# A change to a kernel

A Trainium2 kernel in Tile. Each change is traced through the code before it is run; then its result is given, and at the end why.

## The inputs

From the reference program:

~~~python
D_MODEL = 1024
BATCH = 1
SEQ = 2048
DEPTH = 1
D_MIX = 2 * D_MODEL
D_MLSTM = D_MIX // 2
NH_MLSTM = 8
DH_MLSTM = D_MLSTM // NH_MLSTM
MLSTM_CHUNK = 128
D_LRU = D_MIX - D_MLSTM
NB_LRU = 8
BS_LRU = D_LRU // NB_LRU
LRU_C = 8.0
CONV_W = 4
N_EXPERTS = 32
N_GROUPS = 8
EXPERTS_PER_GROUP = N_EXPERTS // N_GROUPS
TOP_K = 2
D_FF = D_MODEL // 2
MOE_BLOCK = 128
DEEPNORM_ALPHA = (2 * DEPTH) ** 0.25
DEEPNORM_BETA = (8 * DEPTH) ** -0.25
LN_EPS = 1e-5
N_IN = 4 * D_MLSTM + 2 * NH_MLSTM + 2 * D_LRU
IN_SPLITS = (2 * D_MLSTM, 3 * D_MLSTM, 4 * D_MLSTM, 4 * D_MLSTM + NH_MLSTM,
             4 * D_MLSTM + 2 * NH_MLSTM, 4 * D_MLSTM + 2 * NH_MLSTM + D_LRU)
kernel_name = "hymba_mlstm_rglru_deepnorm_grouped_moe"
~~~

The reference program's inputs, by name, type and shape:

~~~text
x: float32 [1, 2048, 1024]
c: float32 [1, 1024]
w_ada: float32 [1, 1024, 6144]
b_ada: float32 [1, 6144]
w_in: float32 [1, 1024, 6160]
b_in: float32 [1, 6160]
w_conv_m: float32 [1, 4, 2048]
b_conv_m: float32 [1, 2048]
mh_norm_g: float32 [1, 1024]
w_conv_r: float32 [1, 4, 1024]
b_conv_r: float32 [1, 1024]
w_a: float32 [1, 8, 128, 128]
b_a: float32 [1, 1024]
w_x: float32 [1, 8, 128, 128]
b_x: float32 [1, 1024]
lru_lambda: float32 [1, 1024]
lru_norm_g: float32 [1, 1024]
w_out: float32 [1, 2048, 1024]
w_router: float32 [1024, 32]
b_router: float32 [32]
w_gate: float32 [1, 32, 1024, 512]
w_up: float32 [1, 32, 1024, 512]
w_down: float32 [1, 32, 512, 1024]
ln_g: float32 [1, 2, 1024]
ln_b: float32 [1, 2, 1024]
~~~

## The kernel

This version passes the check below. Parts that the changes do not touch are left out, as marked.

~~~python
import math
import concourse.bass as bass
import concourse.tile as tile
from concourse import mybir
from concourse.masks import make_identity
F32 = mybir.dt.float32
F32R = mybir.dt.float32r
I32 = mybir.dt.int32
AF = mybir.ActivationFunctionType
ALU = mybir.AluOpType
PSUM = bass.MemoryType.PSUM
DRAM = bass.MemoryType.DRAM
P = 128
D = 1024
S = 2048
KD = D // P
NT = S // P
CH = 512
NCHUNK = S // CH
JC = CH // P
NH = 8
EPS = 1e-5
ALPHA = 2.0 ** 0.25
NE = 32
DFF = 512
BIG = 1e30
LROW = S // P * NE
# ... lines 28 to 37 left out
    def at(self, d, f):
        self.pieces.setdefault(self.n + d, []).append(f)
# ... lines 40 to 52 left out
def mixer_phase(tc, A, cn, ps, slots, y_dram, rows_dram, dec_dram, mods_dram, early):
    nc = tc.nc
    ident = cn["ident"]
# ... lines 56 to 63 left out
    with es:
        kp = es.enter_context(tc.tile_pool(name="kp", bufs=1, reuse_waits="tile"))
        sp = es.enter_context(tc.tile_pool(name="sp", bufs=4, reuse_waits="tile"))
        xp = es.enter_context(tc.tile_pool(name="xp", bufs=4, reuse_waits="tile"))
        tp = es.enter_context(tc.tile_pool(name="tp", bufs=1, reuse_waits="tile"))
        right = es.enter_context(contextlib.ExitStack())
        up = right.enter_context(tc.tile_pool(name="up", bufs=2, side="right", reuse_waits="tile"))
        wp = right.enter_context(tc.tile_pool(name="wp", bufs=5, side="right", reuse_waits="tile"))
        top = es.enter_context(contextlib.ExitStack())
        lp = top.enter_context(tc.tile_pool(name="lp", bufs=1, reuse_waits="tile"))
        rp = top.enter_context(tc.tile_pool(name="rp", bufs=2, reuse_waits="tile"))
        def mm(*a, **k):
            tc.keep_in_program_order(nc.tensor.matmul(*a, **k))
        def tpose(o, i, idn=ident):
            tc.keep_in_program_order(nc.tensor.transpose(o, i, idn))
        def X(shape=(P, D)):
            return xp.tile(list(shape), F32, tag="x", name="x")
        def T(tag, bufs=1, shape=(P, CH), dt=F32):
            pool = lp if tag in ("wab", "xc", "g", "l1", "l2", "l3", "l4", "l5") else tp
            return pool.tile(list(shape), dt, tag=tag, name=tag, bufs=bufs)
# ... lines 84 to 86 left out
            return ps.tile([P, CH], F32, tag="tr", name="tr", bufs=2)
# ... lines 88 to 110 left out
        def stats(x, keep=lambda op: op):
# ... lines 112 to 120 left out
        def stats_s(x, step, s=None):
# ... lines 122 to 127 left out
            nmu, rs, _, st = s
# ... lines 129 to 136 left out
        def norm(x, s, keep=lambda op: op):
# ... lines 138 to 175 left out
        def log1p_exp_neg_abs(x, z, p, w, keep=lambda op: op):
# ... lines 177 to 245 left out
        LRU, HEAD = (4112, 5136), (0, 1024, 2048, 3072)
        order = [(LRU, 0), (LRU, 1), (HEAD, 0)] + [u for n in range(1, NH - 1) for u in ((HEAD, n), (LRU, n + 1))]
        order.append((HEAD, NH - 1))
        seq = [base + n * P for half in range(2) for bases, n in order for base in bases]
        wq = {}
        wstate = {"next": 0, "free": 5}
        def raw_w(i):
            raw = rp.tile([P, KD, P], F32, tag="raw", name="raw")
            return raw, nc.sync.dma_start(raw, w_in[:, seq[i]:seq[i] + P].rearrange("(k p) n -> p k n", p=P))
        def split_w(i, raw, keep=lambda op: op, eng=nc.vector):
            wh = wp.tile([P, KD, P], F32R, tag="wh", name="wh")
            wl = wp.tile([P, KD, P], F32R, tag="wl", name="wl")
            keep(nc.scalar.activation(wh, raw, AF.Copy))
            keep(eng.tensor_sub(wl, raw, wh.bitcast(F32)))
            wq[i] = (wh, wl)
            wstate["next"] += 1
            wstate["free"] -= 1
        def load_w():
            while wstate["free"] > 0 and wstate["next"] < len(seq):
                split_w(wstate["next"], raw_w(wstate["next"])[0])
        def passes(wh, wl, uh, ul):
            return ((wh, ul), (wh, uh), (wl, uh)) if wl else ((wh, ul), (wh, uh))
        def proj(wh, wl, c, m=P):
            p = done.pop((id(wh), c), None)
            if p is not None:
                return p
            p = pacc()
            ab = passes(wh, wl, *uT[c])
            for k in range(KD):
                for n, (a, b) in enumerate(ab):
                    mm(p[:m], a[:, k, :], b[:, k, :], start=(k + n == 0), stop=(k == KD - 1 and n == len(ab) - 1))
                if k in (1, 3, 5):
                    slots.within((k + 1) // 2)
# ... lines 279 to 286 stand in the diff
                slots.end()
        def gates(c):
            p = proj(ifw, None, c, 104)
            ift = T("kw", 1)[0:104]
            nc.scalar.activation(ift, p[0:104], AF.Identity, bias=bif)
            cc_ = colsC[c % 2]
            r = {}
            def g1():
                t = ptr().rearrange("p (j n) -> p j n", n=P)
                for j in range(JC):
                    tpose(t[:, j, 0:104], ift[:, j * P:(j + 1) * P], ident[:104, :104])
# ... lines 298 to 306 left out
            def g2():
                pb = ptr()[:, 480:480 + JC * NH].rearrange("p (j n) -> p j n", n=NH)
                mm(pb, tri, r["lf"], start=True, stop=True)
                ab = sp.tile([P, JC, 40], F32, tag="ab", name="ab", bufs=1)
                nc.vector.tensor_copy(ab[:, :, 8:40], bc(pb[:, :, None, :], [P, JC, 4, NH]))
                nc.vector.tensor_sub(ab[:, :, 0:8], r["i"], ab[:, :, 32:40])
                nc.vector.tensor_copy(cc_[:, :, 0:8], ab[:, :, 0:8])
                r["ab"] = ab
            def g3():
                t = ptr()
                for j in range(JC):
                    tpose(t[0:40, j * P:(j + 1) * P], r["ab"][:, j, :])
# ... lines 319 to 324 left out
                for j in range(JC):
# ... lines 326 to 328 left out
                    nxt = mp[:, j + 1:j + 2] if j < JC - 1 else gcar
# ... lines 330 to 368 left out
        def head(h, c, W):
# ... lines 370 to 377 left out
            for nm in ("q", "k"):
# ... lines 379 to 384 left out
                th = T("th", 1)
# ... lines 386 to 448 left out
            def p3():
                for pr in range(JC // 2):
                    nm_ = ps.tile([P, 2, 130], F32, tag="pair", name="pair", bufs=2)
                    for jj in range(2):
                        j = 2 * pr + jj
                        js = slice(j * P, (j + 1) * P)
                        first = (c == 0 and j == 0)
# ... lines 456 to 474 left out
            def p4():
                t = ptr()
                for j in range(JC):
                    tpose(t[:, j * P:(j + 1) * P], hn[:, j * P:(j + 1) * P])
                y = T("y", 2)
                nc.vector.scalar_tensor_tensor(y, o, 1.0, t, ALU.add, ALU.mult)
                nc.sync.dma_start(y_dram[c][h], y)
            at(0, p1)
            at(0.5 if last else 1, p2)
            at(1 if last else 2, p3)
            at(2 if last else 4, p4)
            end_slot()
        def lru(b, c, W):
# ... lines 488 to 491 left out
            xc = conv(xx, w(0), w(1), w(2), w(3), colB[:, 64 + b:65 + b], "xc")
# ... lines 493 to 495 left out
            g = T("g", 2)
            nc.scalar.activation(g, p, AF.Identity, bias=colB[:, 40 + b:41 + b])
            g2 = T("l4", 1)
            nc.scalar.activation(g2, g, AF.Square)
            nc.gpsimd.tensor_scalar(g2, g2, GC1, GC0, ALU.mult, ALU.add)
            nc.vector.tensor_mul(g2, g2, g)
# ... lines 502 to 507 stand in the diff
                nc.sync.dma_start(raw[:, 1, :], A["w_x"][0, b])
                wh, wl = (T("wab", 2, (P, 2, P), F32R) for _ in range(2))
                nc.scalar.activation(wh, raw, AF.Copy)
                nc.gpsimd.tensor_sub(wl, raw, wh.bitcast(F32))
# ... lines 512 to 525 stand in the diff
                nc.scalar.activation(thi, pi_, AF.Tanh, scale=0.5, bias=hbg[:, 8 + b:9 + b])
                t = T("l3", 1)
                nc.scalar.activation(t, thr, AF.Tanh, scale=sp2[:, b:b + 1], bias=sp2[:, b:b + 1])
                nc.scalar.activation(thr, thr, AF.Exp, scale=sp4[:, b:b + 1], bias=sp4[:, b:b + 1])
                nc.vector.scalar_tensor_tensor(t, thr, 1.0, t, ALU.add, ALU.mult)
                nc.gpsimd.tensor_scalar(thr, t, -1.0, 1.0, ALU.mult, ALU.add)
                nc.vector.scalar_tensor_tensor(t, t, 2.0, t, ALU.subtract, ALU.mult)
                nc.scalar.activation(t, t, AF.Sqrt, scale=-0.25, bias=tiny)
                nc.vector.scalar_tensor_tensor(thi, thi, 1.0, xc, ALU.add, ALU.mult)
# ... lines 535 to 538 left out
            hn = T("hn", 1)
            def q2():
                t1 = ptr()
                for j in range(JC):
                    tpose(t1[:, j * P:(j + 1) * P], g[:, j * P:(j + 1) * P])
# ... lines 544 to 548 left out
                nc.vector.tensor_mul(hn.rearrange("p (j e) -> p j e", e=P), t1.rearrange("p (j e) -> p j e", e=P),
                                     bc(ss[:, :, None], [P, JC, P]))
            def q3():
                t2 = ptr()
                for j in range(JC):
                    tpose(t2[:, j * P:(j + 1) * P], hn[:, j * P:(j + 1) * P])
# ... lines 555 to 561 stand in the diff
            acc = X()
            was = {}
            def load(k):
                if k < KD:
                    was[k] = X()
                    nc.sync.dma_start(was[k], A["w_ada"][0, k * P:(k + 1) * P, (2 + i) * D:(3 + i) * D])
            def step(k):
                load(k + 2)
                wa = was.pop(k)
                if k == 0:
                    op = nc.vector.tensor_scalar(acc, wa, cc[:, 0:1], None, ALU.mult)
                else:
                    op = nc.vector.scalar_tensor_tensor(acc, wa, cc[:, k:k + 1], acc, ALU.mult, ALU.add)
                tc.keep_in_program_order(op)
            def row():
                row = X()[0:1]
                nc.sync.dma_start(row, A["b_ada"][:, (2 + i) * D:(3 + i) * D])
                for q in range(2):
                    p = pacc()
                    mm(p[0:1], ones[:, 0:1], acc[:, q * CH:(q + 1) * CH], start=True, stop=True)
                    nc.vector.tensor_add(row[:, q * CH:(q + 1) * CH], row[:, q * CH:(q + 1) * CH], p[0:1])
                if i == 2:
                    nc.vector.tensor_scalar(row, row, 1.0, None, ALU.add)
                nc.sync.dma_start(mods_dram[i:i + 1], row)
            load(0)
            load(1)
            for k in range(KD):
                at(k, lambda k=k: step(k))
            at(KD, row)
        sh1 = kp.tile([P, KD], F32, name="sh1")
        sc1 = kp.tile([P, KD], F32, name="sc1")
        def load_ada(g):
            wa = up.tile([P, KD, CH], F32, tag="uh" if g % 2 else "ul", name="wa")
            for k in range(KD):
                src = A["w_ada"][0, k * P:(k + 1) * P, 0:2 * D].rearrange("p (s n) -> p s n", s=2)
# ... lines 597 to 599 left out
        def ada_sums(g, wa):
            a = T("cvq", 2)
            def step(k):
                if k == 0:
                    pin(nc.vector.tensor_scalar(a, wa[:, k, :], cc[:, k:k + 1], None, ALU.mult))
                else:
                    pin(nc.vector.scalar_tensor_tensor(a, wa[:, k, :], cc[:, k:k + 1], a, ALU.mult, ALU.add))
            return a, [lambda k=k: step(k) for k in range(KD)]
        def ada_cols(g, a):
# ... lines 609 to 613 left out
            ks = slice(2 * g, 2 * g + 2)
# ... lines 615 to 617 left out
        def parts(c, ks, todo):
            uh, ul = uT[c]
            for (wh, wl), m, p in todo:
                for k in ks:
                    ab = passes(wh, wl, uh, ul)
                    for n, (a, b) in enumerate(ab):
                        mm(p[:m], a[:, k, :], b[:, k, :], start=(k + n == 0), stop=(k == KD - 1 and n == len(ab) - 1))
        def bank(tag, n):
            return ps.tile([P, CH], F32, tag=tag, name="acc", bufs=n)
        def raw_pinned(i):
            raw, op = raw_w(i)
# ... lines 629 to 633 left out
        raws = [raw_pinned(0), raw_pinned(1)]
# ... lines 635 to 658 left out
        first = [((ifw, None), 104, bank("sc", 1))] + [(wq[i], P, bank("acc", 3)) for i in range(2)]
# ... lines 660 to 666 left out
        raws = [raw_pinned(2), raw_pinned(3)]
# ... lines 668 to 670 left out
        for g in range(4):
            ks = (2 * g, 2 * g + 1)
# ... lines 673 to 714 left out
        for (wh, _), _, p in first + second:
# ... lines 716 to 735 left out
        for half in range(2):
            cs = (2 * half, 2 * half + 1)
# ... lines 738 to 790 left out
def out_phase(tc, A, cn, ps, slots, y_dram, mods_dram, z_dram, u2_dram, lists, ring):
    nc = tc.nc
    ident, ones, tri, expm, gcol = (cn[k] for k in ("ident", "ones", "tri", "mhalf", "gcol"))
    from contextlib import ExitStack
    with ExitStack() as es:
        woh = [None] * 16
        wol = [None] * 16
        def pool(name, bufs=1, side=None):
            return es.enter_context(tc.tile_pool(name=name, bufs=bufs, side=side, reuse_waits="tile"))
# ... lines 800 to 809 left out
        def mm(*a, **k):
            tc.keep_in_program_order(nc.tensor.matmul(*a, **k))
        def tpose(o, i, idn=ident):
            tc.keep_in_program_order(nc.tensor.transpose(o, i, idn))
        order = list(range(15, -1, -1))
# ... lines 815 to 868 left out
        raws = {order[0]: load_wo(order[0], X0)}
        with ExitStack() as first:
            yq = first.enter_context(tc.tile_pool(name="yq", bufs=1, reuse_waits="tile"))
# ... lines 872 to 901 left out
        tp = pool("tp2", 2)
        sp = pool("sp2", 2)
# ... lines 904 to 911 left out
        for nm, src in (("g1", mods_dram[0:1]), ("lg", A["ln_g"][0, 0:1]), ("lb", A["ln_b"][0, 0:1]),
                        ("sc2", mods_dram[2:3]), ("sh2", mods_dram[1:2])):
            rowt[nm] = kp.tile([P, D], F32, name="row_" + nm)
            nc.sync.dma_start(rowt[nm], src.to_broadcast([P, D]))
        for m, h, lo in late:
# ... lines 917 to 926 left out
        nc.gpsimd.iota(it8, pattern=[[1, 8]], base=-OFF, channel_multiplier=0, allow_small_or_imprecise_dtypes=True)
        nc.gpsimd.iota(it32, pattern=[[1, NE]], base=-OFF, channel_multiplier=0, allow_small_or_imprecise_dtypes=True)
        macc = kp.tile([P, NE], F32, name="macc")
        nc.gpsimd.memset(macc, OFF / NE - 1.0 / P)
        src = kp.tile([P, NT, 2, 2], F32, name="src")
        nc.gpsimd.iota(src[:, :, :, 0], pattern=[[P, NT], [0, 2]], base=-S, channel_multiplier=1,
                       allow_small_or_imprecise_dtypes=True)
# ... lines 934 to 945 left out
        def project(t):
# ... lines 947 to 954 left out
            for n in range(2):
                ns = slice(n * CH, (n + 1) * CH)
# ... lines 957 to 959 left out
            nc.vector.scalar_tensor_tensor(x, x, mv[:, 0:1], rowt["lg"], ALU.subtract, ALU.mult)
            nc.vector.scalar_tensor_tensor(x, x, rs, rowt["lb"], ALU.mult, ALU.add)
# ... lines 962 to 973 left out
        def route1(t, u, r):
            uT = tp.tile([P, KD, P], F32, tag="u2T", name="u2T", bufs=2)
            for q in range(2):
                pt = ps.tile([P, CH], F32, tag="tr", name="tr", bufs=2)
                for k in range(4):
                    kk = 4 * q + k
# ... lines 980 to 982 left out
        def route2(t, r):
            pr = ps.tile([P, 2, 130], F32, tag="pair", name="rt", bufs=2).rearrange("p a b -> p (a b)")
            aff = sp.tile([P, NE], F32, tag="aff", name="aff")
            def part(k):
# ... lines 987 to 991 left out
        def route3(t, r):
# ... lines 993 to 998 left out
            hi = sp.tile([P, 16], F32, tag="hi", name="hi")
            lo = sp.tile([P, 16], F32, tag="lo", name="lo")
            nc.vector.tensor_max(hi, v[:, :, 0], v[:, :, 1])
            nc.vector.tensor_tensor(lo, v[:, :, 0], v[:, :, 1], ALU.min)
            h2 = hi.rearrange("p (g a) -> p g a", a=2)
# ... lines 1004 to 1012 left out
            def first(vals, n, it, tag, m=None, op=ALU.is_equal):
# ... lines 1014 to 1017 left out
                nc.vector.scalar_tensor_tensor(c, vals, m, it, ALU.is_ge, ALU.mult)
# ... lines 1019 to 1021 left out
            others = first(gs, 8, it8, "g", op=ALU.not_equal)
            sel4 = sel.rearrange("p (g e) -> p g e", e=4)
            nc.vector.scalar_tensor_tensor(sel4, bc(others[:, :, None], [P, 8, 4]), -BIG, sel4, ALU.mult, ALU.add)
            places = sp.tile([P, 2], F32, tag="places", name="places")
            o1 = first(sel, NE, it32, "1", places[:, 0:1])
            nc.vector.scalar_tensor_tensor(sel, o1, -3.0 * BIG, sel, ALU.mult, ALU.add)
            o2 = first(sel, NE, it32, "2", places[:, 1:2])
            M = sp.tile([P, NE], F32, tag="M", name="M")
            nc.vector.tensor_add(M, o1, o2)
            r["M"], r["o"], r["i"] = M, (o1, o2), places
            gt = sp.tile([P, 2], F32, tag="gt", name="gt")
            tmp = sp.tile([P, NE], F32, tag="tmp", name="tmp")
# ... lines 1034 to 1038 left out
            nc.vector.tensor_scalar(src[:, t, :, 1], gt, den, None, ALU.mult)
        def route4(t, r):
            rk = r["pr"][:, 192:192 + NE]
            mm(rk, tri, r["M"], start=True, stop=False)
            mm(rk, ones, macc, start=False, stop=True)
            q = sp.tile([P, 2], F32, tag="q", name="q")
            for j, o in enumerate(r["o"]):
                tmp = sp.tile([P, NE], F32, tag="tmp", name="tmp")
                nc.vector.scalar_tensor_tensor(tmp, rk, 1.0, o, ALU.mult, ALU.mult, accum_out=q[:, j:j + 1])
# ... lines 1048 to 1060 stand in the diff
                    in_=src[:, t, j, :], in_offset=None)
        for ls in lists:
            nc.sync.dma_start(ls.rearrange("(p f) c -> p (f c)", p=P), zero)
        nc.sync.dma_start(z_dram[S:S + P, :], zero)
        for t in range(NT):
            if t + 1 < NT:
                load_y(t + 1)
            project(t)
        slots.drain()
        pc = ps.tile([P, 2, 130], F32, tag="pair", name="rt", bufs=2).rearrange("p a b -> p (a b)")
        mm(pc[:, 0:NE], ones, macc, start=True, stop=True)
        nc.vector.tensor_scalar(cn["cnt"], pc[:, 0:NE], 1.0 - OFF * P / NE, None, ALU.add)
def moe_phase(tc, A, cn, u2_dram, lists, z_dram, mods_dram, out, nstat=4):
    nc = tc.nc
    ident, cnt = cn["ident"], cn["cnt"]
    SPL, LATE = 15, 9
    RAW, AHEAD = 39 - 2 * SPL, SPL - 12
    NZ = 6
    order = [4 * (i % 8) + i // 8 for i in range(NE)]
    from contextlib import ExitStack
    with ExitStack() as es:
        tp = es.enter_context(tc.tile_pool(name="tp3", bufs=1, reuse_waits="tile"))
        sp = es.enter_context(tc.tile_pool(name="sp3", bufs=1, reuse_waits="tile"))
        wp = es.enter_context(tc.tile_pool(name="wp3", bufs=SPL, reuse_waits="tile"))
        ps = es.enter_context(tc.tile_pool(name="ps3", bufs=3, space=PSUM, reuse_waits="tile"))
        keep = tc.keep_in_program_order
        def mm(*a, **k):
            keep(nc.tensor.matmul(*a, **k))
        def tpose(o, i, idn=ident):
            keep(nc.tensor.transpose(o, i, idn))
        def copy(o, i, scale=1.0):
# ... lines 1092 to 1105 stand in the diff
                    op = queue.dma_start(t.rearrange("p (k f) -> p k f", f=DFF), src.rearrange("(k p) f -> p k f", p=P))
                else:
# ... lines 1108 to 1165 stand in the diff
                for k in range(4):
                    kk = 4 * q + k
                    tpose(pt[:, k * P:(k + 1) * P], xg[:, kk * P:(kk + 1) * P])
                pts[q] = pt.rearrange("p (k t) -> p k t", t=P)
            def out(q):
# ... lines 1171 to 1177 stand in the diff
            step(1)
            out(0)
# ... lines 1180 to 1192 stand in the diff
                keep(nc.vector.tensor_mul(th[:, qs[q]], th[:, qs[q]], pu[q][:, 0:DFF // 2]))
            def hid_t(q):
                for k in range(qs[q].start, qs[q].stop, P):
                    tpose(pth[:, k:k + P], th[:, k:k + P])
# ... lines 1197 to 1203 stand in the diff
                        mm(pd[n], a[:, ks], b[:, n * CH:(n + 1) * CH], start=(k == 0 and b is dh and a is hh),
                           stop=(k == 3 and a is hl))
            th = tp.tile([P, DFF], F32, tag="th", name="th")
            hh = tp.tile([P, DFF], F32R, tag="hh", name="hh")
            hl = tp.tile([P, DFF], F32R, tag="hl", name="hl")
            if first:
                high(e, *range(AHEAD, 9))
                low(e, *range(AHEAD, 8))
            tags = (("gu", 2), ("gu", 2), ("gui", 1)) if first else (("gui", 1), ("tr", 3), ("tr", 3))
            pg, *pu = (lambda: [ps.tile([P, CH], F32, tag=t, name="pgu", bufs=n) for t, n in tags])()
            for ks in (range(4), range(4, KD)):
                for n in range(3):
                    ffn(pg, 0, slice(0, DFF), n, ks)
            keep(nc.scalar.activation(th, pg, AF.Silu))
            if first:
                high(e, 9, 10, 11)
                low(e, *range(8, LATE))
            for q, n in ((0, 0), (0, 1), (1, 0), (0, 2)):
                ffn(pu[q], 4, qs[q], n)
            hid(0)
            if first:
                low(e, LATE)
            pth = ps.tile([P, CH], F32, tag="tr", name="tr", bufs=3)
            ffn(pu[1], 4, qs[1], 1)
            hid_t(0)
            ffn(pu[1], 4, qs[1], 2)
            hid(1)
            if first:
                low(e, LATE + 1)
            if nxt:
                nxt, step, out = turn(nxt)
                step(0)
            pd = [ps.tile([P, CH], F32, tag="pd", name="pd", bufs=2) for _ in range(2)]
            down(0)
            hid_t(1)
            if nxt:
                step(1)
                out(0)
            if first:
                low(e, *range(LATE + 2, 12))
                high(e + 1, 0)
            if nxt:
                out(1)
            for k in range(1, 4):
                down(k)
            if first:
                low(e + 1, 0)
                for k in range(1, AHEAD):
                    high(e + 1, k)
                    low(e + 1, k)
            yo = tp.tile([P, D], F32, tag="yo" if first else "yoi", name="yo")
            for n in range(2):
                ns = slice(n * CH, (n + 1) * CH)
                if first and e + 1 < NE:
                    copy(yo[:, ns], pd[n], scale=gate)
# ... lines 1259 to 1292 stand in the diff
            pd = [ps.tile([P, CH], F32, tag="pd", name="pd", bufs=2) for _ in range(2)]
            def hid_t(q):
                pt = ps.tile([P, CH], F32, tag="tr", name="tr", bufs=3)
# ... lines 1296 to 1327 stand in the diff
                keep(nc.gpsimd.tensor_mul(yo, yo, g2row[0:yo.shape[0]]))
            return yo, row
        def scatter(yo, row, to, **k):
            keep(nc.gpsimd.indirect_dma_start(out=to, out_offset=bass.IndirectOffsetOnAxis(ap=row, axis=0),
# ... lines 1332 to 1341 stand in the diff
            st = sp.tile([P, 16], F32, tag="st", name="st")[0:n]
            mv, rs = st[:, 12:14], st[:, 14:15]
            for i in range(2):
                ns = slice(i * CH, (i + 1) * CH)
                nc.vector.tensor_add(x[:, ns], x[:, ns], z[0:n, ns])
                nc.vector.bn_stats(st[:, 6 * i:6 * i + 6], x[:, ns])
            nc.vector.bn_aggr(mv, st[:, 0:12])
            nc.vector.tensor_scalar(rs, mv[:, 1:2], EPS, None, ALU.add)
            nc.gpsimd.tensor_tensor(rs, rs, cn["mhalf"][0:n, 0:1], ALU.pow)
            nc.vector.scalar_tensor_tensor(x, x, mv[:, 0:1], lg[0:n], ALU.subtract, ALU.mult)
            nc.vector.scalar_tensor_tensor(x, x, rs, lb[0:n], ALU.mult, ALU.add)
            return x, row
        def stats_z(x, keep=lambda op: op):
            st = sp.tile([P, 3], F32, tag="sz", name="sz", bufs=4)
            nmu, ss, rs = (st[:, i:i + 1] for i in range(3))
            nc.scalar.activation(junk, x, AF.Copy, scale=-1.0 / D, accum_out=nmu)
            nc.scalar.activation(junk, x, AF.Square, bias=nmu, accum_out=ss)
            keep(nc.vector.tensor_scalar(rs, ss, 1.0 / D, EPS, ALU.mult, ALU.add))
            keep(nc.gpsimd.tensor_tensor(rs, rs, cn["mhalf"][:, 0:1], ALU.pow))
            return nmu, rs
        def norm_z(t, x, st, keep=lambda op: op):
            nmu, rs = st
# ... lines 1364 to 1383 stand in the diff
                e = order[i]
                with tc.If(n > b * P + P // 2) as wide:
                    t = turned(f)
                    if b + 1 < nstat:
                        f2 = fetch(e, b + 1, xs, "i")
                    put(block(i, t)[1], beside)
                    with tc.If(n > (b + 1) * P):
                        if b + 1 < nstat:
                            more(i, n, b + 1, f2, xs, put)
                        else:
                            nb = nc.values_load(nblk[0:1, e:e + 1], min_val=0, max_val=S // P)
# ... lines 1395 to 1422 stand in the diff
            norm_z(t, xz[t], stats_z(xz[t]))
        def rest():
            nxt = stats_z(xz[NZ], keep)
            for t in range(NZ, NT):
                cur, nxt = nxt, stats_z(xz[t + 1], keep) if t + 1 < NT else None
                norm_z(t, xz[t], cur, keep)
            scatter(*fin, out)
        def put(o, beside=lambda: None):
            r = finish(o, gather_z(o[1]))
# ... lines 1432 to 1438 stand in the diff
def program(tc, A, out):
    from contextlib import ExitStack
    with ExitStack() as es:
        cp = es.enter_context(tc.tile_pool(name="cp", bufs=1, reuse_waits="tile"))
        dp = es.enter_context(tc.tile_pool(name="dp", bufs=1, space=DRAM))
        cn = consts(tc, cp)
        y_dram = [dp.tile([16, P, CH], F32, name=f"y_dram{c}") for c in range(NCHUNK)]
        rows_dram = dp.tile([2, NH, S], F32, name="rows_dram")
        dec_dram = dp.tile([NCHUNK, NH, JC], F32, name="dec_dram")
        mods_dram = dp.tile([4, D], F32, name="mods_dram")
        z_dram = dp.tile([S + P, D], F32, name="z_dram")
        u2_dram = dp.tile([S, D], F32, name="u2_dram")
        lists = [dp.tile([P * LROW, 2], F32, name=f"list{j}") for j in range(2)]
        with tc.tile_pool(name="ps", bufs=1, space=PSUM, reuse_waits="tile") as ps:
            slots = Slots()
            ring = []
            outs = out_phase(tc, A, cn, ps, slots, y_dram, mods_dram, z_dram, u2_dram, lists, ring)
            def early(X):
                ring.append(X)
                next(outs)
            mixer = mixer_phase(tc, A, cn, ps, slots, y_dram, rows_dram, dec_dram, mods_dram, early)
            for step in (mixer, outs, mixer, outs):
                next(step, None)
        moe_phase(tc, A, cn, u2_dram, lists, z_dram, mods_dram, out)
def consts(tc, cp):
    nc = tc.nc
    cn = {}
    ident = cp.tile([P, P], F32, name="ident")
    make_identity(nc, ident)
# ... lines 1468 to 1471 left out
    nc.gpsimd.affine_select(mask, mask, pattern=[[1, P]], compare_op=ALU.is_ge, fill=BIG, base=0,
                            channel_multiplier=-1)
    tri = cp.tile([P, P], F32, name="tri")
    nc.gpsimd.affine_select(tri, ones, pattern=[[1, P]], compare_op=ALU.is_ge, fill=0.0, base=0,
                            channel_multiplier=-1)
# ... lines 1477 to 1482 left out
    cn["cnt"] = cp.tile([P, NE], I32, name="cnt")
    cn.update(ident=ident, ones=ones, mask=mask, mhalf=mhalf, tiny=tiny)
# ... lines 1485 to 1488 left out
def kernel(**inputs):
# ... lines 1490 to 1493 left out
    arrays, A = {}, {}
    for name in _INS:
        a = np.ascontiguousarray(inputs[name])
        arrays[f"in_{name}_dram"] = a
        A[name] = nc.dram_tensor(f"in_{name}_dram", a.shape, mybir.dt.from_np(a.dtype), kind="ExternalInput").ap()
# ... lines 1499 to 1503 left out
~~~

## The check

Each version is built for the chip and then run in the instruction-level simulator with its race detector on. The run must end, and the outputs must be finite and agree with the reference within bounds. A version can fail by a data race, a semaphore race, a deadlock, NaN or inf, wrong values, a read of memory that it has not written, or a refusal by the build. The simulator fills memory that was never written with NaN and refuses most reads of bytes that still belong to an earlier tile. Tile gives a tile its slot at its first write; tiles of one tag take their slots in the order in which the code first writes them, while other ready work may be reordered; a deadlock over slots is found when the kernel is built.

## Change 1, to the kernel above

~~~diff
--- before.py
+++ after.py
@@ -279,8 +279,8 @@
             return p
         done = {}
         beforehand = [False]
-        when = {0: (0.25, 1.5, 3, 5), (0, 0): (0.25, 1, 2.75, 4), (1, 0): (1.25, 2, 4, 5.5),
-                1: (1, 3.25, 4.75, 7), (0, 1): (0.25, 1.5, 4, 5.5), (1, 1): (0.25, 1.5, 4, 6)}
+        when = {0: (0.25, 1.5, 3, 5), (0, 0): (1, 2.75, 4), (1, 0): (2, 4, 5.5),
+                1: (1, 3.25, 4.75, 7), (0, 1): (1.5, 4, 5.5), (1, 1): (1.5, 4, 6)}
         at = slots.at
         def end_slot():
             if not beforehand[0]:
@@ -502,6 +502,11 @@
             nc.scalar.activation(g2, g2, AF.Tanh)
             nc.vector.scalar_tensor_tensor(g, g2, 1.0, g, ALU.add, ALU.mult)
             r = {}
+            def whole():
+                w = T("wab", 2, (P, 2, P))
+                nc.sync.dma_start(w[:, 0, :], A["w_a"][0, b])
+                nc.sync.dma_start(w[:, 1, :], A["w_x"][0, b])
+                r["ab"] = ((w, xc),)
             def q0():
                 raw = rp.tile([P, KD, P], F32, tag="raw", name="raw")[:, 0:2, :]
                 nc.sync.dma_start(raw[:, 0, :], A["w_a"][0, b])
@@ -512,14 +517,13 @@
                 xh, xl = T("l4", 1, dt=F32R), T("l5", 1, dt=F32R)
                 nc.scalar.activation(xh, xc, AF.Copy)
                 nc.vector.tensor_sub(xl, xc, xh.bitcast(F32))
-                r["w"], r["x"] = (wh, wl), (xh, xl)
+                r["ab"] = (wh, xh), (wl, xh), (wh, xl)
             def q1():
-                (wh, wl), (xh, xl) = r["w"], r["x"]
                 pr_, pi_ = pacc(), pacc()
+                n = len(r["ab"])
                 for i, p_ in enumerate((pr_, pi_)):
-                    mm(p_, wh[:, i, :], xh, start=True, stop=False)
-                    mm(p_, wl[:, i, :], xh, start=False, stop=False)
-                    mm(p_, wh[:, i, :], xl, start=False, stop=True)
+                    for k, (w, x) in enumerate(r["ab"]):
+                        mm(p_, w[:, i, :], x, start=(k == 0), stop=(k == n - 1))
                 thr = T("l1", 1)
                 nc.scalar.activation(thr, pr_, AF.Tanh, scale=0.5, bias=hbg[:, b:b + 1])
                 thi = T("l2", 1)
@@ -555,7 +559,12 @@
                 y = T("y", 2)
                 nc.scalar.activation(y, t2, AF.Copy)
                 nc.sync.dma_start(y_dram[c][8 + b], y)
-            for d, f in zip(when.pop((b, c), (0.25, 1.5, 4.5, 6.5)), (q0, q1, q2, q3)):
+            *first, q1_, q2_, q3_ = when.pop((b, c), (0.5, 2.25, 5.25, 7.25))
+            if first:
+                at(first[0], q0)
+            else:
+                whole()
+            for d, f in (q1_, q1), (q2_, q2), (q3_, q3):
                 at(d, f)
             end_slot()
         def ada_part(i):
@@ -1048,13 +1057,15 @@
             nc.vector.tensor_add(macc, macc, r["M"])
             qi = sp.tile([P, 2], I32, tag="qi", name="qi")
             nc.vector.tensor_copy(qi, q)
-            nc.vector.tensor_scalar(qi, qi, P - 1, None, ALU.bitwise_and)
-            lo = sp.tile([P, 2], F32, tag="qlo", name="qlo")
-            nc.vector.tensor_copy(lo, qi)
+            lo = sp.tile([P, 2], I32, tag="qlo", name="qlo")
+            nc.vector.tensor_scalar(lo, qi, P - 1, None, ALU.bitwise_and)
+            nc.vector.tensor_scalar(qi, qi, 7, 5, ALU.arith_shift_right, ALU.arith_shift_left)
+            nc.vector.tensor_scalar(q, lo, P // 2, 1.0 - P, ALU.is_ge, ALU.mult)
+            nc.vector.scalar_tensor_tensor(q, lo, 2.0, q, ALU.mult, ALU.add)
+            nc.vector.tensor_sub(src[:, t, :, 0], src[:, t, :, 0], q)
+            nc.vector.tensor_add(r["i"], r["i"], qi)
             ri = sp.tile([P, 2], I32, tag="ri", name="ri")
-            nc.vector.scalar_tensor_tensor(q, q, NE / P, r["i"], ALU.mult, ALU.add)
-            nc.vector.scalar_tensor_tensor(ri, lo, LROW - NE / P, q, ALU.mult, ALU.add)
-            nc.vector.tensor_sub(src[:, t, :, 0], src[:, t, :, 0], lo)
+            nc.vector.scalar_tensor_tensor(ri, q, float(LROW), r["i"], ALU.mult, ALU.add)
             for j in range(2):
                 nc.gpsimd.indirect_dma_start(
                     out=lists[j], out_offset=bass.IndirectOffsetOnAxis(ap=ri[:, j:j + 1], axis=0),
@@ -1092,14 +1103,14 @@
             keep(nc.scalar.activation(o, i, AF.Copy, scale=scale))
         def sub(o, a, b):
             keep(nc.vector.tensor_sub(o, a, b))
-        raws = {}
-        ws = {}
-        nload = [0]
-        def load(upto, queue=nc.sync):
-            while nload[0] < min(upto, 12 * NE):
-                e, i = divmod(nload[0], 12)
+        def places(tag, n, dt):
+            return [wp.tile([P, D], dt, tag=f"{tag}{i}", name=f"{tag}{i}", bufs=1) for i in range(n)]
+        raws, whs, wls = places("raw", RAW, F32), places("wh", SPL, F32R), places("wl", SPL, F32R)
+        def load(j, queue=nc.sync):
+            if j < 12 * NE:
+                e, i = divmod(j, 12)
                 e = order[e]
-                t = wp.tile([P, D], F32, tag="raw", name="raw", bufs=RAW)
+                t = raws[j % RAW]
                 if i < 8:
                     k = i % 4
                     src = A["w_up" if i >= 4 else "w_gate"][0, e, 256 * k:256 * (k + 1), :]
@@ -1108,58 +1119,64 @@
                     op = queue.dma_start(t, A["w_down"][0, e, P * (i - 8):P * (i - 7), :])
                 if queue is nc.gpsimd:
                     keep(op)
-                raws[nload[0]] = t
-                nload[0] += 1
+        def ws(j):
+            return whs[j % SPL], wls[j % SPL]
         def high(e, *ks):
-            if e < NE:
-                for i in ks:
-                    i += 12 * e
-                    h = wp.tile([P, D], F32R, tag="wh", name="wh", bufs=SPL)
-                    copy(h, raws[i])
-                    ws[i] = [h]
+            for j in (12 * e + k for k in ks if e < NE):
+                copy(ws(j)[0], raws[j % RAW])
         def low(e, *ks):
-            if e < NE:
-                for i in ks:
-                    i += 12 * e
-                    lo = wp.tile([P, D], F32R, tag="wl", name="wl", bufs=SPL)
-                    sub(lo, raws.pop(i), ws[i][0].bitcast(F32))
-                    ws[i].append(lo)
-                    load(i + 1 + RAW)
+            for j in (12 * e + k for k in ks if e < NE):
+                h, lo = ws(j)
+                sub(lo, raws[j % RAW], h.bitcast(F32))
+                load(j + RAW)
         g2row = tp.tile([P, D], F32, name="g2row")
         nc.scalar.dma_start(g2row, mods_dram[3:4].to_broadcast([P, D]))
         NB = nstat * NE
-        spare = sp.tile([P, 1], F32, name="spare")
-        nc.gpsimd.iota(spare, pattern=[[0, 1]], base=S, channel_multiplier=1, allow_small_or_imprecise_dtypes=True)
+        H = P // 2
+        spare = sp.tile([P, 2], F32, name="spare")
+        for i in range(2):
+            nc.gpsimd.iota(spare[:, i:i + 1], pattern=[[0, 1]], base=S, channel_multiplier=i + 1,
+                           allow_small_or_imprecise_dtypes=True)
+        def sums(src, m, n, into):
+            ls = [into] + [tp.tile([P, D], F32, tag="yoi", name="l1")[0:m, 0:2 * n].rearrange("p (n c) -> p n c", c=2)]
+            for j in range(2):
+                nc.sync.dma_start(ls[j], src(j))
+            nc.vector.tensor_add(into, *ls)
         def entries(src, n, tag):
-            ls = []
-            for j in range(2):
-                l = sp.tile([P, n, 2], F32, tag=f"l{j}" + tag, name=f"l{j}")
-                nc.sync.dma_start(l, src(j))
-                ls.append(l)
-            nc.vector.tensor_add(ls[0], ls[0], ls[1])
+            l = sp.tile([P, n, 2], F32, tag="l" + tag, name="l")
+            sums(src, P, n, l)
             rows = sp.tile([P, 2, n], I32, tag="rows" + tag, name="rows")
-            nc.vector.tensor_scalar(rows[:, 1, :], ls[0][:, :, 0], spare, None, ALU.add)
+            nc.vector.tensor_scalar(rows[:, 1, :], l[:, :, 0], spare[:, 0:1], None, ALU.add)
             keep(nc.vector.tensor_scalar(rows[:, 0, :], rows[:, 1, :], S - 1, None, ALU.bitwise_and))
-            return rows, ls[0][:, :, 1]
+            return rows, l[:, :, 1]
         nblk = sp.tile([P, NE], I32, name="nblk", bufs=1)
         nc.vector.tensor_scalar(nblk, cnt, P - 1, None, ALU.add)
         nc.vector.tensor_scalar(nblk, nblk, 7, None, ALU.arith_shift_right)
         lv = [ls.rearrange("(p f) c -> p f c", p=P) for ls in lists]
         rows_b, gate_b = entries(lambda j: lv[j][:, 0:NB, :], NB, "")
+        lh = [ls.rearrange("(p f) c -> p f c", p=H) for ls in lists]
+        half = tp.tile([P, D], F32, tag="xgi", name="half", bufs=2)[0:H, 0:2 * NB].rearrange("p (n c) -> p n c", c=2)
+        sums(lambda j: lh[j][:, 0:NB, :], H, NB, half)
+        rows_h = sp.tile([H, NB], I32, name="rows_h")
+        gate_h = sp.tile([H, NB], F32, name="gate_h")
+        nc.vector.tensor_scalar(rows_h, half[:, :, 0], spare[0:H, 1:2], None, ALU.add)
+        nc.vector.tensor_copy(gate_h, half[:, :, 1])
         def gather(row, xg, src=u2_dram):
             keep(nc.gpsimd.indirect_dma_start(out=xg, out_offset=None, in_=src,
                                               in_offset=bass.IndirectOffsetOnAxis(ap=row, axis=0)))
             return xg
         def fetch(e, b, xg, v=""):
             i = b * NE + e
-            return (gate_b[:, i:i + 1], rows_b[:, 1, i:i + 1]), gather(rows_b[:, 0, i:i + 1], xg), v
+            return (gate_b[:, i:i + 1], rows_b[:, 1, i:i + 1], i), gather(rows_b[:, 0, i:i + 1], xg), v
         def fetch_at(i, xg):
             rows, gate = entries(lambda j: lv[j][:, bass.ds(i, 1), :], 1, "d")
-            return (gate, rows[:, 1, :]), gather(rows[:, 0, :], xg), "i"
+            return (gate, rows[:, 1, :], None), gather(rows[:, 0, :], xg), "i"
+        xg_first = tp.tile([P, D], F32, name="xg_first")
+        x_first = tp.tile([P, KD, 2, P], F32R, name="x_first")
         def turn(f):
             at, xg, v = f
-            xh = tp.tile([P, KD, P], F32R, tag="xh" + v, name="xh", bufs=1)
-            xl = tp.tile([P, KD, P], F32R, tag="xl" + v, name="xl", bufs=1)
+            x = tp.tile([P, KD, 2, P], F32R, tag="x" + v, name="x", bufs=1) if v else x_first
+            xh, xl = x[:, :, 0, :], x[:, :, 1, :]
             pts = {}
             def step(q):
                 pt = ps.tile([P, CH], F32, tag="tr", name="tr", bufs=3)
@@ -1171,7 +1188,7 @@
                 k4 = slice(4 * q, 4 * q + 4)
                 copy(xh[:, k4, :], pts[q])
                 sub(xl[:, k4, :], pts[q], xh[:, k4, :].bitcast(F32))
-            return (at, xh, xl), step, out
+            return (at, x), step, out
         def turned(f):
             t, step, out = turn(f)
             step(0)
@@ -1180,13 +1197,14 @@
             out(1)
             return t
         def block(e, f, nxt=None, first=False):
-            (gate, row), xh, xl = f
+            (gate, row, _), x = f
+            xh, xl = x[:, :, 0, :], x[:, :, 1, :]
             qs = slice(0, DFF // 2), slice(DFF // 2, DFF)
             parts = (xh, 0), (xl, 0), (xh, 1)
             def ffn(pp, i0, c, n, ks=range(KD)):
                 a, b = parts[n]
                 for k in ks:
-                    w = ws[12 * e + i0 + k // 2][b]
+                    w = ws(12 * e + i0 + k // 2)[b]
                     mm(pp[:, 0:c.stop - c.start], a[:, k, :], w[:, (k % 2) * DFF + c.start:(k % 2) * DFF + c.stop],
                        start=(n == 0 and k == 0), stop=(n == 2 and k == KD - 1))
             def hid(q):
@@ -1197,7 +1215,7 @@
                 copy(hh[:, qs[q]], pth[:, qs[q]])
                 sub(hl[:, qs[q]], pth[:, qs[q]], hh[:, qs[q]].bitcast(F32))
             def down(k):
-                dh, dl = ws[12 * e + 8 + k]
+                dh, dl = ws(12 * e + 8 + k)
                 ks = slice(k * P, (k + 1) * P)
                 for a, b in ((hh, dh), (hh, dl), (hl, dh)):
                     for n in range(2):
@@ -1259,34 +1277,34 @@
                 else:
                     keep(nc.vector.scalar_tensor_tensor(yo[:, ns], pd[n], gate, g2row[:, ns], ALU.mult, ALU.mult))
             return nxt, (yo, row, first and e + 1 < NE)
-        def narrow(e, f):
-            (gate, row), xg, v = f
-            H = P // 2
-            lo, hi = slice(0, H), slice(H, P)
-            x2 = tp.tile([P, KD, P], F32R, tag="xh" + v, name="x2", bufs=1)
-            part = tp.tile([P, D], F32, tag="xl" + v, name="part", bufs=1)[lo]
+        lo, hi = slice(0, H), slice(H, P)
+        def beside(o, pt):
+            copy(o[:, :, lo], pt)
+            sub(o[:, :, hi], pt, o[:, :, lo].bitcast(F32))
+        def fold(o, pp, w):
+            copy(w, pp[hi])
+            keep(nc.vector.tensor_add(o, pp[lo], w))
+        def narrow(e, f, nxt=None, first=False):
+            (_, _, i), x = f
+            gate, row = gate_h[:, i:i + 1], rows_h[:, i:i + 1]
+            x2 = x.rearrange("p k s t -> p k (s t)")[:, :, 0:2 * P:2]
+            yo = tp.tile([P, D], F32, tag="yo" if first else "yoi", name="yo")[lo]
+            part = yo
+            if first:
+                part = tp.tile([P, 2 * D], F32, tag="xi", name="part", bufs=1)[lo]
             gate2 = sp.tile([P, 1], F32, tag="gate2", name="gate2")
-            copy(gate2[hi], gate[lo])
-            def split(o, pt):
-                copy(o[:, :, lo], pt)
-                sub(o[:, :, hi], pt, o[:, :, lo].bitcast(F32))
-            for k4 in (slice(0, 4), slice(4, 8)):
-                pt = ps.tile([P, CH], F32, tag="tr", name="tr", bufs=3)[:, 0:4 * H]
-                for k in range(4):
-                    kk = k4.start + k
-                    tpose(pt[:, k * H:(k + 1) * H], xg[lo, kk * P:(kk + 1) * P], ident[lo, lo])
-                split(x2[:, k4, :], pt.rearrange("p (k t) -> p k t", t=H))
+            copy(gate2[hi], gate)
+            if first:
+                high(e, *range(AHEAD, 9))
+                low(e, *range(AHEAD, 8))
             def ffn(pp, i0, c, mid=None):
                 for k in range(KD):
                     if mid and k == 4:
                         mid()
                     for b in range(2):
-                        w = ws[12 * e + i0 + k // 2][b]
+                        w = ws(12 * e + i0 + k // 2)[b]
                         mm(pp[:, 0:c.stop - c.start], x2[:, k, :], w[:, (k % 2) * DFF + c.start:(k % 2) * DFF + c.stop],
                            start=(k + b == 0), stop=(k + b == KD))
-            def fold(o, pp, w):
-                copy(w, pp[hi])
-                keep(nc.vector.tensor_add(o, pp[lo], w))
             th = tp.tile([P, DFF], F32, tag="th", name="th")[lo]
             h2 = tp.tile([P, 4, P], F32R, tag="hh", name="h2")
             cs = slice(0, DFF // 2), slice(DFF // 2, DFF)
@@ -1296,32 +1314,63 @@
                 for k in range(2):
                     c = (2 * q + k) * P
                     tpose(pt[:, k * H:(k + 1) * H], th[:, c:c + P], ident[lo, lo])
-                split(h2[:, 2 * q:2 * q + 2, :], pt[:, 0:P].rearrange("p (k t) -> p k t", t=H))
+                beside(h2[:, 2 * q:2 * q + 2, :], pt[:, 0:P].rearrange("p (k t) -> p k t", t=H))
             def down(k):
                 for b in range(2):
                     for n in range(2):
-                        mm(pd[n], h2[:, k, :], ws[12 * e + 8 + k][b][:, n * CH:(n + 1) * CH],
+                        mm(pd[n], h2[:, k, :], ws(12 * e + 8 + k)[b][:, n * CH:(n + 1) * CH],
                            start=(k + b == 0), stop=(k + b == 4))
-            for q, c in enumerate(cs):
-                pg = ps.tile([P, CH], F32, tag="gui", name="pg", bufs=1)
-                pu = ps.tile([P, CH], F32, tag="tr", name="pu", bufs=3)
-                ffn(pg, 0, c)
-                fold(th[:, c], pg[:, 0:DFF // 2], part[:, c])
-                keep(nc.scalar.activation(th[:, c], th[:, c], AF.Silu))
-                ffn(pu, 4, c, (lambda: hid_t(0)) if q else None)
+            def up_half(q, pu):
+                c = cs[q]
                 fold(part[:, c], pu[:, 0:DFF // 2], part[:, DFF + c.start:DFF + c.stop])
                 keep(nc.vector.tensor_mul(th[:, c], th[:, c], part[:, c]))
-            down(0)
-            hid_t(1)
-            down(1)
-            down(2)
-            down(3)
-            yo = tp.tile([P, D], F32, tag="yoi", name="yo")[lo]
+            if first:
+                pg = ps.tile([P, CH], F32, tag="gu", name="pg", bufs=2)
+                pu = [ps.tile([P, CH], F32, tag=t, name="pu", bufs=n) for t, n in (("gu", 2), ("gui", 1))]
+                ffn(pg, 0, slice(0, DFF))
+                fold(th, pg, part[:, 0:DFF])
+                keep(nc.scalar.activation(th, th, AF.Silu))
+                high(e, 9, 10, 11)
+                low(e, 8, 9)
+                ffn(pu[0], 4, cs[0])
+                up_half(0, pu[0])
+                nxt, step, out = turn(nxt)
+                step(0)
+                low(e, 10)
+                ffn(pu[1], 4, cs[1], lambda: hid_t(0))
+                up_half(1, pu[1])
+                step(1)
+                out(0)
+                low(e, 11)
+                high(e + 1, 0)
+                down(0)
+                hid_t(1)
+                out(1)
+                down(1)
+                down(2)
+                low(e + 1, 0)
+                down(3)
+                for k in range(1, AHEAD):
+                    high(e + 1, k)
+                    low(e + 1, k)
+            else:
+                for q, c in enumerate(cs):
+                    pg = ps.tile([P, CH], F32, tag="gui", name="pg", bufs=1)
+                    pu = ps.tile([P, CH], F32, tag="tr", name="pu", bufs=3)
+                    ffn(pg, 0, c)
+                    fold(th[:, c], pg[:, 0:DFF // 2], part[:, c])
+                    keep(nc.scalar.activation(th[:, c], th[:, c], AF.Silu))
+                    ffn(pu, 4, c, (lambda: hid_t(0)) if q else None)
+                    up_half(q, pu)
+                down(0)
+                hid_t(1)
+                for k in range(1, 4):
+                    down(k)
             for n in range(2):
                 ns = slice(n * CH, (n + 1) * CH)
                 copy(part[:, ns], pd[n][hi], scale=gate2[hi])
-                keep(nc.vector.scalar_tensor_tensor(yo[:, ns], pd[n][lo], gate[lo], part[:, ns], ALU.mult, ALU.add))
-            return yo, row[lo], True
+                keep(nc.vector.scalar_tensor_tensor(yo[:, ns], pd[n][lo], gate, part[:, ns], ALU.mult, ALU.add))
+            return nxt, (yo, row, True)
         def scaled(o):
             yo, row, scale = o
             if scale:
@@ -1332,10 +1381,10 @@
                                               in_=yo, in_offset=None, **k))
         def store(o):
             scatter(*scaled(o), z_dram, compute_op=ALU.add)
-        def rows_tile(v=""):
-            return tp.tile([P, D], F32, tag="xg" + v, name="xg", bufs=2 if v else 1)
+        def rows_tile():
+            return tp.tile([P, D], F32, tag="xgi", name="xg", bufs=2)
         def gather_z(row):
-            return gather(row, rows_tile("i")[0:row.shape[0]], z_dram)
+            return gather(row, rows_tile()[0:row.shape[0]], z_dram)
         def finish(o, z):
             x, row = scaled(o)
             n = x.shape[0]
@@ -1364,20 +1413,20 @@
             keep(nc.vector.scalar_tensor_tensor(x, x, nmu, lg, ALU.add, ALU.mult))
             keep(nc.vector.scalar_tensor_tensor(x, x, rs, lb, ALU.mult, ALU.add))
             nc.sync.dma_start(out[t * P:(t + 1) * P, :], x)
-        load(4)
+        for j in range(4):
+            load(j)
         high(0, *range(AHEAD))
-        cur = fetch(order[0], 0, rows_tile())
-        load(RAW, nc.gpsimd)
+        cur = fetch(order[0], 0, xg_first)
+        for j in range(4, RAW):
+            load(j, nc.gpsimd)
         low(0, *range(AHEAD))
         cur = turned(cur)
-        nxt = fetch(order[1], 0, rows_tile())
+        nxt = fetch(order[1], 0, xg_first)
         for i in range(NE - 1):
             e = order[i]
-            cur, o = block(i, cur, nxt, first=True)
             n = nc.values_load(cnt[0:1, e:e + 1], min_val=0, max_val=S)
-            xn = rows_tile() if i + 2 < NE else None
-            def both():
-                f = fetch(order[i + 2], 0, xn) if i + 2 < NE else None
+            def both(o):
+                f = fetch(order[i + 2], 0, xg_first) if i + 2 < NE else None
                 store(o)
                 return f
             def more(i, n, b, f, xs, put, beside=lambda: None):
@@ -1395,28 +1444,34 @@
                             with tc.For_i(nstat, nb, 1) as b:
                                 put(block(i, turned(fetch_at(b * NE + e, xs)))[1])
                 with wide.Else():
-                    put(narrow(i, f), beside)
-            with tc.If(n > P) as cmp:
-                xs = rows_tile("i")
-                f = fetch(e, 1, xs, "i")
-                nxt = both()
-                more(i, n, 1, f, xs, lambda o, beside=None: store(o))
-            with cmp.Else():
-                both()
+                    put(narrow(i, turned(f))[1], beside)
+            with tc.If(n > H) as small:
+                then, o = block(i, cur, nxt, first=True)
+                with tc.If(n > P) as cmp:
+                    xs = rows_tile()
+                    f = fetch(e, 1, xs, "i")
+                    following = both(o)
+                    more(i, n, 1, f, xs, lambda o, beside=None: store(o))
+                with cmp.Else():
+                    both(o)
+            with small.Else():
+                both(narrow(i, cur, nxt, first=True)[1])
+            cur, nxt = then, following
         i, e = NE - 1, order[NE - 1]
-        junk = rows_tile()
+        junk = xg_first
         z = gather_z(cur[0][1])
-        def room(tag, name):
-            return wp.tile([P, D], F32, tag=tag, name=name, bufs=RAW if tag == "raw" else SPL)
-        lg, lb = room("wh", "lg"), room("wl", "lb")
-        xz = [room(t, "xz") for t in ("wh", "wl", "wh", "wl")]
+        def room(tag, q, name="xz"):
+            i = (12 * NE + q) % (RAW if tag == "raw" else SPL)
+            return wp.tile([P, D], F32, tag=f"{tag}{i}", name=name, bufs=1)
+        lg, lb = room("wh", 0, "lg"), room("wl", 0, "lb")
+        xz = [room(t, q) for q in (1, 2) for t in ("wh", "wl")]
         nc.scalar.dma_start(lg, A["ln_g"][0, 1:2].to_broadcast([P, D]))
         nc.scalar.dma_start(lb, A["ln_b"][0, 1:2].to_broadcast([P, D]))
         _, o = block(i, cur, first=True)
         n = nc.values_load(cnt[0:1, e:e + 1], min_val=0, max_val=S)
         fin = finish(o, z)
-        xz += [room("raw", "xz") for t in range(RAW)]
-        xz += [room(t, "xz") for t in ("wh", "wl", "wh")]
+        xz += [room("raw", q) for q in range(RAW)]
+        xz += [room(t, q) for t, q in (("wh", 3), ("wl", 3), ("wh", 4))]
         for t in range(NT):
             keep(nc.sync.dma_start(xz[t], z_dram[t * P:(t + 1) * P, :]))
         for t in range(NZ):
@@ -1432,7 +1487,7 @@
             beside()
             scatter(*r, out)
         with tc.If(n > P) as cmp:
-            xs = rows_tile("i")
+            xs = rows_tile()
             more(i, n, 1, fetch(e, 1, xs, "i"), xs, put, rest)
         with cmp.Else():
             rest()
~~~

### Trace

1. Hunks in order.
- `when`: four `(b, c)` keys drop to three times.
- `whole()`: one F32 tile of tag `wab` (2 bufs, pool `lp`), filled by two DMAs; `r["ab"] = ((w, xc),)`.
- `q0`/`q1`: the matmuls loop over `r["ab"]` into two `pacc()` banks.
- Scheduling: `q0` only when four times are given; new default times.
- `route4`: new list index arithmetic on `qi`, `lo`, `q`, `r["i"]`, `ri`, `src`.
- `places`: persistent tiles `raw0..8`, `wh0..14`, `wl0..14` in `wp3`; `load`, `ws`, `high`, `low` index modulo RAW and SPL.
- `spare` gets two columns; `sums` stages in tag `yoi`; `half` (tag `xgi`), `rows_h`, `gate_h`.
- `xg_first`, `x_first` persistent; `turn` returns one interleaved `x`.
- `block` unpacks the new tuple.
- `narrow`: stride-2 operand `x2`, `part` in tag `xi` or aliased to `yo`, new `first` path.
- `rows_tile` is always `xgi`.
- Main loop: `If(n > H)` chooses `block` or `narrow`.
- `room`: new tiles in the persistent tags.

2. `when`. A 3-tuple leaves `first == []`, so `whole()` runs. Keys `0` and `1` are integers and not popped by `(b, c)`. `whole` writes both halves of `w` before `q1`; one matmul per bank, `start=True, stop=True`. F32 by F32 operands match. It takes one `wab` slot, `q0` two, and each is freed by its `q1`. With the later default, `q1` at 2.25 must precede the next `q0`'s `wab` write. In `order` a HEAD unit sits between LRU units from the third unit on. The adjacent units (LRU 0, LRU 1) use `whole`. Chunk spacing stands in lines 738 to 790, left out; this remains a possible build deadlock, unproven.

3. Constants. RAW = 39 − 30 = 9, AHEAD = 3, LROW = 16·32 = 512, H = 64. `macc` starts at OFF/NE − 1/P, so `q` = rank + 4·OFF with a 0-based rank. The places hold e − OFF. `(qi >> 7) << 5` gives 32·block + OFF when 4·OFF is a multiple of 128, which the old `bitwise_and` also needed for `lo`. The offset cancels: `r["i"]` = e + 32·block.

4. Permutation. `q = (lo >= 64)·(−127) + 2·lo`: lo 0→0, 63→126, 64→1, 127→127. It is a bijection on 0..127. `ri = q·512 + e + 32·block`, maximum 127·512 + 511 = 65535, inside `P * LROW`. `src` holds token − S − q. `entries` adds `spare[:, 0]` = S + p with p = q, which restores the token; empty entries give S + p < S + P. Is `r["i"]` read after being altered? `first` used it earlier in `route3`; its only later printed read is `ri`.

5. Half lists. `lh` has p = 64, row length 1024. Row p, column f < NB = 128 is flat entry 2p·512 + f, which is partition q = 2p. `spare[0:H, 1]` = S + 2p restores the token; empty ones reach at most S + 126. `rows_h` serves only scatter and `gather_z` on `z_dram` (S + P rows) and, in `put`, `out`, as `row[lo]` did. `half` is read wholly into `rows_h` and `gate_h` before `xgi` is reused. The `yoi` staging tile is written by DMA before `tensor_add` reads it.

6. `x2`. `(s t)` has 256 columns; `0:256:2` takes columns 0..63 as high parts of tokens t = 0, 2, …, 126 and 64..127 as their low parts. This matches ranks 0..63 and the `lo`/`hi` fold. The step is along the free dimension, which the Trainium skill, "SBUF — State Buffer", allows for dims after dim 0. Whether a stepped F32R stationary operand is accepted, the Trainium skill does not say. With n ≤ 64 all tokens are in even rows; the inner `narrow` has n ≤ b·P + 64, likewise.

7. `stop=(k + b == KD)`: k = 7, b = 1 is the last matmul; in `down`, k = 3, b = 1 gives 4. Both hold with `c` 512 wide, one bank.

8. Weight ring in `narrow(first)`. For e = 0: `high` 3..8 reads raws 3..8, all loaded. `low` 0..2 had loaded j = 9..11 into raws 0..2; `low` 3..7 loads 12..16. `high(9,10,11)` reads raws 0..2. `low` covers 3..7, 8, 9, 10, 11 and `high` 3..11, as in `block`. `low(e,8)` precedes `down(0)`, `low(e,11)` precedes `down(3)`. `high(e+1, 0..2)` writes j = 12..14, slots 12..14; for e = 1, j = 24..26, slots 9..11, apart from live 12..23 (slots 12..14, 0..8). `high(1, 3..8)` overwrites slots 0..5 after expert 0's matmuls, ordered by Tile's tracking on the same tile. Both branches leave the ring in the same state, and extra blocks read j = 12e..12e+11, still intact.

9. Aliasing `part = yo` when not first. `fold` writes `part[:, c]` before reading; `up_half` copies into `part[:, 512+c]`, adds into `part[:, c]`. At the end `copy(part[:, ns], …)` precedes an in-place `scalar_tensor_tensor` on the same elements. Its SBUF inputs `gate` and `part` both start at partition 0. `gate2[hi]` comes from a cross-partition copy, now from `gate_h`.

10. `x_first` overwrite. In `narrow(first)`, `x2` views `x_first`, and `out(0)` writes k 0..3 after `ffn(pu[1])` was traced, so the write waits on those reads. In `block`, `out(0)` follows the last `ffn`. `xg_first` is refilled in `both` after `step(0)` and `step(1)`. At i = 30, `nxt` is expert 31's fetch and `both` fetches nothing. `then` and `following` name persistent tiles only, so they are valid on either branch. `junk = xg_first` is free by then.

11. PSUM slots in `narrow(first)`: `gu` ×2, `gui` ×1, `pd` ×2, `tr` 3 bufs. `step(0)` holds a `tr` until `out(0)`; `hid_t(0)` takes one and frees it by `beside`; `step(1)` takes the third, held until `out(1)`; `hid_t(1)` reuses one freed by `beside` or `out(0)`, both traced before. Peak is three. `xi` (16 × 512 B = 8 KiB) equals `part`'s 2·D·4 bytes and is not otherwise live in that branch.

12. `room`. 384 mod 15 = 9: `lg`, `lb` take slot 9, `xz` slots 10, 11. Expert 31 uses j = 372..383, slots 12..14, 0..8; slots 9..11 last held expert 30's 369..371. Later rooms take slots 12, 13 (q = 3, 4), needing release of tiles that `more(i, …)` still reads inside the final `If`, while the `xz` DMAs stand before it. Those are `xz[13..15]`. Is this a cycle? `put` there calls `beside` = `rest`, which reads them; `block(i, …)` reads `ws(372)` first. The new tile's DMA is traced before the `If`, yet the old tile's release depends on readers inside it. Testing against the old code: `ws[372]` came from a 15-deep rotation, and the rooms took allocations 384.. of `wh`: lg, two xz, then two more, 387 and 388, slots 12 and 13 again, so the same overlap would appear. Recount: `xz` has 4 + 9 + 3 = 16 tiles, so the count stands. Lines 1395 to 1422 left out nothing here that resolves it; how Tile treats a slot wait across an `If` is not stated, and no failure follows from the printed lines. The overlap is unchanged by this diff.

13. Space: `x_first` replaces `xh`+`xl`, `xi` replaces `xhi`+`xli`, `l0`/`l1` shrink; growth is about 1 KiB. The total cannot be formed.

14. Weighing. Index arithmetic, ring order and PSUM counts close. The open points are builder acceptance of the stepped F32R operand and the I32 inputs, the retimed LRU pieces, and single-pass F32 gate matmuls. None is a shown fault. The riskiest new access is the overwrite of `x_first` while `x2` views it, closed by `out(0)` standing after `ffn(pu[1], 4, cs[1], …)`. A pass is forecast.

Verdict before the run: it passes the check (chance of passing: 62 in 100).

### Result

The version deadlocked.

~~~text
DeadlockException: Deadlock detected!
Tile xz_59259 (needed by I-59275, InstDMACopy from kernel.py::1476) is waiting for a slot of tag 'wh12' of pool 'wp3' (bufs=1); all of that tag's slots are held by wh12_16750.
If the tiles on a line above must be live at the same time, raise bufs= for their tag or give some of them another tag.
  line 1555, in kernel: with tile.TileContext(nc) as tc:
~~~

## Trying a fix

`xz_59259` waits for the one slot of `wh12`, held by `wh12_16750`. Since (384 + 3) mod 15 = 12, it is `room("wh", 3)`, `xz[13]`. Expert 31's first weights, 372, also lie there; `more` reads them inside the last `If`, and `rest` there needs `xz[13]`: a cycle. Step 12 saw the overlap but wrongly called it unchanged. Formerly all 15 `wh` slots shared a tag, so `xz[13]` could take the slot of `xz[0]` or `xz[2]`, dead before the `If`: `NZ` is 6. One tag per place removed that choice. `("wl", 3)` and `("wh", 4)` repeat the slip at `wl12` and `wh13`. The last three rooms must name the places of finished tiles: q 1, 1 and 2, those of `xz[0]`, `xz[1]` and `xz[2]`.

~~~diff
--- before.py
+++ after.py
@@ -1472,5 +1472,5 @@
         fin = finish(o, z)
         xz += [room("raw", q) for q in range(RAW)]
-        xz += [room(t, q) for t, q in (("wh", 3), ("wl", 3), ("wh", 4))]
+        xz += [room(t, q) for t, q in (("wh", 1), ("wl", 1), ("wh", 2))]
         for t in range(NT):
             keep(nc.sync.dma_start(xz[t], z_dram[t * P:(t + 1) * P, :]))
~~~

`xz[13]`, `xz[14]` and `xz[15]` now wait only for `norm_z` and the output DMAs of `xz[0]`, `xz[1]` and `xz[2]`, all before the final `If` and independent of the three late loads. Expert 31's places 12 to 14 and 0 to 8 stay untouched, and no space is added. The message came from the build, so faults seen only later may still show: the stepped F32R operand, the half lists or the single-pass gates. A pass is likelier. Chance of passing: 80 in 100.

The patched version passed the check.

The run confirms that the three late tiles fit in the places of finished ones; it passed, though not on a chip. The patch cures the fault and undoes no other line. "must name" is too strong: `wl11`, which `xz[3]` frees, would serve too. "now wait only for" is false: `keep` also orders these loads behind the earlier `xz` loads, and they read what the scatters put into `z_dram`.

## Why change 1 failed

A slot is taken at a tile's first write and freed after the last use of the tile that held it, and an `If` is scheduled as one unit. So a load that stands before the `If` and is needed in it cannot wait for a tile read inside it. The message names the slot and its holder; that both uses lie in the `If` is read from the printed code.

On a chip. The build stops while the instructions are being ordered, so no program exists and nothing reaches a chip.

The trace in hindsight. Step 12 reached the cycle: rooms "needing release of tiles that `more(i, …)` still reads inside the final `If`, while the `xz` DMAs stand before it". It dismissed it with "slots 12 and 13 again, so the same overlap would appear", "no failure follows from the printed lines" and "The overlap is unchanged by this diff". That assumed, unchecked, that a shared tag hands out slots in strict rotation. In the old `room`, `bufs=SPL` covered one tag. Twelve weights plus `lg`, `xz[0]` and `xz[2]` filled `wh`, and the fixed index in the new `room` shows that a freed place there no longer helps. Step 14 then left the point off its list and named the overwrite of `x_first` as the riskiest access.

Step 2 said the adjacent LRU units use `whole`. The 3-tuples cover only chunks 0 and 1, so chunks 2 and 3 use `q0`. Step 13's growth of about 1 KiB is also wrong: `rows_h` and `gate_h` add 512 B each per partition, and one list tile of 1 KiB goes, so the net is about zero.

To carry over. When a shared tag with many bufs is split into indexed `bufs=1` tags, compute for every later tile the exact tag it lands on and find the last use of that tag's holder. If that use cannot run until the new tile is written, the build deadlocks; an `If` that holds that use and also needs the new tile, first written before it, is such a case.
